# A change to a kernel

A Trainium2 kernel in Tile. Each change is traced through the code before it is run; then its result is given, and at the end why.

## The inputs

From the reference program:

~~~python
D_MODEL = 4096
BATCH = 1
SEQ = 256
DEPTH = 1
N_META = 16
ATTN_HEADS = 16
HEAD_DIM = 128
D_ATTN = ATTN_HEADS * HEAD_DIM
D_CONV = D_MODEL - D_ATTN
CONV_GROUPS = 16
CONV_WIDTH = 3
D_MIX = D_ATTN + D_CONV
D_IN = 4 * D_ATTN + 4 * D_CONV
Q_BLOCK = 128
EPS = 1e-6
kernel_name = "hymba_stickbreak_shortconv_hybrid"
_drawn_inputs = setup_inputs
def setup_inputs(seed: int = 0) -> dict:
    key = jax.random.key(seed)
    ks = jax.random.split(key, 10)
    f32 = jnp.float32
    x = jax.random.normal(ks[0], (BATCH, SEQ, D_MODEL), f32)
    meta_tokens = jax.random.normal(ks[1], (N_META, D_MODEL), f32)
    norm_g = 1.0 + 0.01 * jax.random.normal(ks[2], (DEPTH, D_MODEL), f32)
    w_in = jax.random.normal(ks[3], (DEPTH, D_MODEL, D_IN), f32) * (D_MODEL ** -0.5)
    conv_w = jax.random.normal(ks[4], (DEPTH, CONV_WIDTH, D_CONV), f32) * (CONV_WIDTH ** -0.5)
    attn_norm_g = 1.0 + 0.01 * jax.random.normal(ks[5], (DEPTH, D_ATTN), f32)
    conv_norm_g = 1.0 + 0.01 * jax.random.normal(ks[6], (DEPTH, D_CONV), f32)
    w_out = jax.random.normal(ks[7], (DEPTH, D_MIX, D_MODEL), f32) * (D_MIX ** -0.5)
    final_norm_g = 1.0 + 0.01 * jax.random.normal(ks[8], (D_MODEL,), f32)
    return {"x": x, "meta_tokens": meta_tokens, "norm_g": norm_g, "w_in": w_in,
            "conv_w": conv_w, "attn_norm_g": attn_norm_g, "conv_norm_g": conv_norm_g,
            "w_out": w_out, "final_norm_g": final_norm_g}
def setup_inputs(seed=0):
    import zlib
    import numpy as np
    out = dict(_drawn_inputs(seed))
    spreads = {}
    factors = {'norm_g': 4.176, 'attn_norm_g': 8.0, 'conv_norm_g': 8.0, 'final_norm_g': 5.659}
    for name, (base, spread) in spreads.items():
        noise = np.random.default_rng([zlib.crc32(name.encode()), seed]).standard_normal(out[name].shape)
        drawn = base * np.exp(spread * noise) if base else spread * noise
        out[name] = __import__('jax').numpy.asarray(drawn.astype(out[name].dtype))
    for name, factor in factors.items():
        out[name] = (out[name] * factor).astype(out[name].dtype)
    return out
~~~

## The kernel

This version passes the check below.

~~~python
import math
from contextlib import ExitStack
import concourse.bass as bass
import concourse.tile as tile
from concourse import mybir
from concourse._compat import with_exitstack
F32 = mybir.dt.float32
F32R = mybir.dt.float32r
I32 = mybir.dt.int32
AF = mybir.ActivationFunctionType
ALU = mybir.AluOpType
AX = mybir.AxisListType
P = 128
D = 4096
KC = D // P
SEQ = 256
META = 16
L = SEQ + META
XROW = 320
HEADS = 16
UNITS = 32
UNITS_PER = 16
GROUPS = 8
EPS = 1e-6
ZW = 416
NEG = -1.0e30
SEED = float(0x5F1FFFF9)
NA = 2.38924456
NB = 0.703952253
RS = -0.375 * NB
WARM = 10
LOADS, SPLITS, RING = 7, 4, 6
HELD = (1, 4, 7, 10, 13)
LENT = (2, 0, 5, 3, 8, 6, 11, 9, 14, 12, 15)
SJ = (2, 0, 1, 5, 3, 4, 8, 6, 7, 11, 9, 10, 14, 12, 13, 15)
BARE = (10, 13)
OUT_ORDERS = (
    (0, 1, 2, 3, 4, 5, 6, 7, 8, 12, 9, 14, 10, 15, 11, 13),
    (0, 1, 2, 3, 8, 4, 9, 5, 10, 6, 11, 7, 12, 14, 13, 15),
    (0, 1, 8, 2, 9, 3, 10, 4, 11, 5, 12, 6, 13, 7, 14, 15),
    (0, 1, 8, 2, 9, 3, 10, 4, 11, 5, 12, 6, 13, 7, 14, 15),
)
OUT_SJ = (8, 9, 10, 11, 12, 13)
MIXED = {(0, "A"): 1, (1, "B"): 2, (3, "A"): 3, (6, "B"): 4, (7, "B"): 6, (10, "A"): 5}
def hwid(g):
    return 384 if g == GROUPS + 3 else 512
def sevens(g):
    return OUT_SJ[1:3] if g == GROUPS else OUT_SJ if g > GROUPS else SJ if g else ()
def seven(g, j):
    return j in sevens(g)
def in_pieces():
    out, zone = [], []
    def pair(g, j):
        for q in "ABTU" if seven(g, j) else "AB":
            out.append((q, g, j))
    def block(u, b, kcs):
        for kc in kcs:
            out.append(("p", (u, b), kc))
    def blocks_of(g, pairs):
        return [(2 * g + u, b, kcs) for u, b in pairs for kcs in ((0, 1), (2, 3))]
    first = ((0, 0), (0, 1), (0, 2), (0, 3), (1, 0), (1, 1), (1, 2))
    last = ((1, 3),)
    for g in range(GROUPS):
        if g:
            for t in blocks_of(g - 1, last):
                block(*t)
        else:
            for j in range(KC // 2):
                pair(g, j)
                if 4 <= j < 13:
                    out.append(("x", j - 4))
        zone += [("R", g)] * (len(out) - len(zone))
        todo = blocks_of(g, first)
        for c, j in enumerate(sevens(g)):
            pair(g, j)
            if c not in BARE:
                block(*todo.pop(0))
        for t in todo:
            block(*t)
        zone += [("S", g)] * (len(out) - len(zone))
    for i, t in enumerate(blocks_of(GROUPS - 1, last)):
        block(*t)
        if i:
            out.append(("m", 0))
    zone += [("Z", GROUPS - 1)] * (len(out) - len(zone))
    return out, zone
G0, CW0, AG0, CG0, NPAR = 0, 32, 80, 96, 112
@with_exitstack
def kernel_body(ctx, tc, xt, xin, xm, par, fg, w1, w2, out):
    nc = tc.nc
    const = ctx.enter_context(tc.tile_pool(name="const", bufs=1))
    wk = ctx.enter_context(tc.tile_pool(name="wk", bufs=1))
    wp = ctx.enter_context(tc.tile_pool(name="wp", bufs=4))
    wp.tile([P, 56], F32, name="pad_w", bufs=1)
    wk.tile([P, 46], F32, name="pad_wk")
    pp = ctx.enter_context(tc.tile_pool(name="pp", bufs=1, space=bass.MemoryType.PSUM))
    dp = ctx.enter_context(tc.tile_pool(name="dp", bufs=1, space=bass.MemoryType.DRAM))
    turn = [0]
    free = [[4, 5, 6, 7]]
    hd = {}
    def bank(nm, i=None):
        if i is None:
            i = free[0][turn[0] % len(free[0])]
            turn[0] += 1
        return pp.tile([P, 512], F32, tag=f"b{i}", name=nm)
    ones = wk.tile([P, P], F32, tag="zl0", name="ones")
    nc.vector.memset(ones, 1.0 / P)
    warm = bank("warm")
    for _ in range(WARM):
        nc.tensor.matmul(out=warm[:, :P], lhsT=ones, rhs=ones, start=True, stop=True)
    pt = const.tile([P, NPAR], F32, name="pt")
    nc.sync.dma_start(out=pt, in_=par)
    pieces, zone = in_pieces()
    ends, fin, top = {}, {}, {}
    for i, p in enumerate(pieces):
        if p[0] == "p":
            ends[p[1]] = i
        elif p[0] in "ABTU":
            top[p[1]] = i
        if p[0] == "p" and zone[i][0] == "S":
            fin[p[1][0] // 2] = i
    n1 = len(pieces)
    for g in range(GROUPS, GROUPS + 4):
        for at_, j in enumerate(OUT_ORDERS[g - GROUPS]):
            for q in "ABTU" if seven(g, j) else "AB":
                pieces.append((q, g, j))
                if g == GROUPS and (at_, q) in MIXED:
                    pieces.append(("m", MIXED[at_, q]))
                if g == GROUPS + 1 and (at_, q) == (4, "A"):
                    pieces.append(("k", 6))
        fin[g] = len(pieces) - 1
    for kc in range(8):
        pieces.append(("o", 8, kc))
    n = len(pieces)
    real = [i for i, p in enumerate(pieces) if p[0] in "ABTUpo"]
    nth = {i: sum(k < i for k in real) for i in range(n)}
    where, c1, c2 = {}, 0, 0
    for i, p in enumerate(pieces):
        if p[0] in "pAB" and i < n1:
            where[i] = w1[c1]
            c1 += 1
        elif p[0] in "ABo":
            where[i] = w2[c2]
            c2 += 1
    sumd = {j: dp.tile([P, 2, 4, P], F32, name=f"sumd{j}") for j in LENT}
    mixd = [dp.tile([P, 4, SEQ], F32, name=f"mixd{g}") for g in range(GROUPS - 1)]
    ident = const.tile([P, P], F32, name="ident")
    nc.vector.memset(ident, 0.0)
    nc.gpsimd.affine_select(out=ident, in_=ident, pattern=[[-1, P]], compare_op=ALU.not_equal, fill=1.0,
                            base=0, channel_multiplier=1)
    eight = const.tile([P, META], F32, name="eight")
    nc.vector.memset(eight, 1.0)
    nc.gpsimd.affine_select(out=eight, in_=eight, pattern=[[-8, META]], compare_op=ALU.is_ge, fill=0.0,
                            base=0, channel_multiplier=1)
    nc.gpsimd.affine_select(out=eight, in_=eight, pattern=[[8, META]], compare_op=ALU.is_ge, fill=0.0,
                            base=7, channel_multiplier=-1)
    at = const.tile([P, 4 * P], F32, name="at")
    nc.vector.memset(at[:, :P], 0.0)
    a3 = const.tile([META, P], F32, name="a3")
    nc.vector.memset(a3, 0.0)
    zmask = const.tile([P, L], F32, name="zmask")
    nc.vector.memset(zmask, 0.0)
    nc.gpsimd.affine_select(out=zmask[:, L - P:], in_=zmask[:, L - P:], pattern=[[-1, P]],
                            compare_op=ALU.is_gt, fill=NEG, base=0, channel_multiplier=1)
    half = const.tile([P, 1], F32, name="half")
    nc.vector.memset(half, 0.5)
    rstd = const.tile([P, L], F32, name="rstd")
    rstd2 = const.tile([P, SEQ + 2], F32, name="rstd2")
    rt = const.tile([P, 2], F32, name="rt")
    rq = const.tile([P, 2], F32, name="rq")
    rt2 = const.tile([P, 2], F32, name="rt2")
    fac = const.tile([P, 8], F32, name="fac")
    sq9 = const.tile([P, 9], F32, name="sq9")
    def rsqrt_raw(src, n, eps, x, y, t):
        v = nc.vector
        v.tensor_scalar(out=x, in0=src, scalar1=1.0 / n, scalar2=eps, op0=ALU.mult, op1=ALU.add)
        v.tensor_scalar(out=y.bitcast(I32), in0=x.bitcast(I32), scalar1=-0.5, scalar2=SEED,
                        op0=ALU.mult, op1=ALU.add)
        v.tensor_tensor(out=t, in0=y, in1=y, op=ALU.mult)
        v.tensor_tensor(out=t, in0=t, in1=x, op=ALU.mult)
        v.scalar_tensor_tensor(out=y, in0=t, scalar=-NA, in1=y, op0=ALU.add, op1=ALU.mult)
        v.scalar_tensor_tensor(out=t, in0=y, scalar=NB * NB, in1=y, op0=ALU.mult, op1=ALU.mult)
        v.tensor_tensor(out=t, in0=t, in1=x, op=ALU.mult)
        v.scalar_tensor_tensor(out=t, in0=t, scalar=-10.0 / 3.0, in1=t, op0=ALU.add, op1=ALU.mult)
        v.scalar_tensor_tensor(out=y, in0=t, scalar=5.0, in1=y, op0=ALU.add, op1=ALU.mult)
        return y
    def small(nm):
        return [wk.tile([P, 8], F32, tag=f"sm{i}", name=f"{nm}{i}") for i in range(3)]
    xctx = ExitStack()
    xp = xctx.enter_context(tc.tile_pool(name="xp", bufs=1, side="right"))
    xs = [xp.tile([P, 4, 2, XROW], F32R, name=f"xs{j}") for j in range(8)]
    xp.tile([P, 40], F32, name="pad_x")
    sctx = ExitStack()
    sp = sctx.enter_context(tc.tile_pool(name="sp", bufs=1))
    S = {j: sp.tile([P, 2, 4, P], F32R, name=f"sum{j}") for j in HELD}
    xr = {}
    def load_x(j, parts=1):
        t = wk.tile([P, 2, L], F32, tag="cb0" if j % 2 else "cq", name=f"xr{j}")
        for i in range(parts):
            c = slice(2 * i // parts, 2 * (i + 1) // parts)
            nc.sync.dma_start(out=t[:, c, :], in_=xt[:, 2 * j + c.start:2 * j + c.stop, :])
        xr[j] = t
    def prep_x(j, parts=1):
        t = xr.pop(j)
        x = xs[j // 2][:, 2 * (j % 2):2 * (j % 2) + 2, :, :L]
        for i in range(2):
            g = pt[:, G0 + 2 * j + i:G0 + 2 * j + i + 1]
            if i or parts == 2:
                nc.vector.tensor_scalar(out=t[:, i, :], in0=t[:, i, :], scalar1=g, scalar2=None, op0=ALU.mult)
            else:
                nc.scalar.mul(out=t[:, i, :], in_=t[:, i, :], mul=g)
            if parts == 2:
                nc.scalar.copy(out=x[:, i, 0, :], in_=t[:, i, :])
                nc.vector.tensor_tensor(out=x[:, i, 1, :], in0=t[:, i, :], in1=x[:, i, 0, :].bitcast(F32), op=ALU.subtract)
        if parts == 1:
            nc.scalar.copy(out=x[:, :, 0, :], in_=t)
            nc.vector.tensor_tensor(out=x[:, :, 1, :], in0=t, in1=x[:, :, 0, :].bitcast(F32), op=ALU.subtract)
        if j in HELD:
            token_sums(S[j], t[:, :, META:], j)
    def lent(j):
        return sp.tile([P, 2, 4, P], F32R, tag="lent", name=f"lent{j}", bufs=2)
    def late_sums(j):
        x = xs[j // 2][:, 2 * (j % 2):2 * (j % 2) + 2, :, META:L].bitcast(F32)
        t = wk.tile([P, 2, SEQ], F32, tag="cb1", name=f"xt{j}")
        nc.vector.tensor_tensor(out=t, in0=x[:, :, 0], in1=x[:, :, 1], op=ALU.add)
        d = lent(j)
        f = raw_sums(t, j)
        yield 3
        nc.scalar.copy(out=d[:, 0], in_=f)
        yield 1
        nc.vector.tensor_tensor(out=d[:, 1], in0=f, in1=d[:, 0].bitcast(F32), op=ALU.subtract)
        yield 1
        nc.sync.dma_start(out=sumd[j], in_=d.bitcast(F32))
    def kept_sums(d, t, j):
        f = raw_sums(t, f"o{j}", V)
        yield 1
        nc.scalar.copy(out=d[:, 0], in_=f)
        yield 1
        nc.vector.tensor_tensor(out=d[:, 1], in0=f, in1=d[:, 0].bitcast(F32), op=ALU.subtract)
    def raw_sums(t, j, v=nc.gpsimd):
        a11, a21 = t[:, 0, :P], t[:, 0, P:]
        a12, a22 = t[:, 1, :P], t[:, 1, P:]
        f = wk.tile([P, 4, P], F32, tag="u2", name=f"sf{j}", bufs=2)
        v.tensor_tensor(out=f[:, 0, :], in0=a21, in1=a22, op=ALU.subtract)
        v.tensor_tensor(out=f[:, 2, :], in0=a11, in1=a21, op=ALU.subtract)
        v.tensor_tensor(out=f[:, 1, :], in0=f[:, 0, :], in1=a11, op=ALU.subtract)
        v.tensor_tensor(out=f[:, 3, :], in0=a12, in1=f[:, 1, :], op=ALU.add)
        return f
    def token_sums(dst, t, j):
        f = raw_sums(t, j)
        nc.scalar.copy(out=dst[:, 0], in_=f)
        nc.vector.tensor_tensor(out=dst[:, 1], in0=f, in1=dst[:, 0].bitcast(F32), op=ALU.subtract)
    mixh, mixl = [], []
    def open_mix(g0):
        if g0 == 0:
            sctx.close()
        mixp = ctx.enter_context(tc.tile_pool(name=f"mixp{g0}", bufs=1))
        mixh.extend(mixp.tile([P, 4, SEQ], F32R, name=f"mixh{g}") for g in range(g0, g0 + 4))
        mixl.extend(mixp.tile([P, 4, SEQ], F32R, name=f"mixl{g}") for g in range(g0, g0 + 4))
    raws, splits, S2 = {}, {}, {}
    def load(i):
        p = pieces[i]
        if p[0] in "TU":
            return
        if p[:2] == ("A", 0) and p[2] > 0:
            load_x(p[2])
        if p[0] == "A" and 0 < p[1] < GROUPS and p[2] in LENT and seven(*p[1:]):
            S[p[2]] = lent(p[2])
            nc.sync.dma_start(out=S[p[2]].bitcast(F32), in_=sumd[p[2]])
        t = wp.tile([P, 1024], F32, tag="raw", name=f"raw{i}", bufs=5)
        raws[i] = t
        if p[0] == "x":
            if p[1] < 8:
                r, c = divmod(p[1], 4)
                nc.sync.dma_start(out=t, in_=xin[r * P:(r + 1) * P, c * 1024:(c + 1) * 1024])
            else:
                nc.sync.dma_start(out=t[:, :512], in_=xm)
        elif p[0] in "mk":
            nc.sync.dma_start(out=t.rearrange("p (a b) -> p a b", a=4), in_=mixd[p[1]])
        elif i < 2:
            for h in range(2):
                nc.sync.dma_start(out=t[:, 512 * h:512 * h + 512], in_=where[i][:, 512 * h:512 * h + 512])
                if i == 0 and h == 0:
                    nc.sync.dma_start(out=xr[0][:, 1:, :], in_=xt[:, 1:2, :])
        else:
            w = 2 * hwid(p[1]) if p[0] in "AB" else 1024
            nc.sync.dma_start(out=t[:, :w], in_=where[i][:, :w])
    sums = {}
    def split(i):
        p = pieces[i]
        if p[:2] == ("A", 0):
            prep_x(p[2], 2 if p[2] == 0 else 1)
        parts = 2 if i < 2 else 1
        if p[0] == "x":
            t = raws.pop(i)
            w = 1024 if p[1] < 8 else 512
            nc.scalar.activation(out=t[:, :w], in_=t[:, :w], func=AF.Square, accum_out=sq9[:, p[1]:p[1] + 1])
            return
        if p[0] in "mk":
            t = raws.pop(i).rearrange("p (a b) -> p a b", a=4)
            if p[0] == "k":
                for q in range(2):
                    S2[12 + q] = wk.tile([P, 2, 4, P], F32R, tag="cb0" if q else "cq", name=f"osum{12 + q}")
                    later(now[0], kept_sums, S2[12 + q], t[:, 2 * q:2 * q + 2], 12 + q)
                return
            h, lo = mixh[p[1]], mixl[p[1]]
            nc.scalar.copy(out=h, in_=t)
            for q in range(2):
                j = 2 * p[1] + q
                if j in OUT_SJ and j < 12:
                    S2[j] = fgs["pool"].tile([P, 2, 4, P], F32R, tag=f"keep{j - 8}", name=f"osum{j}")
                    later(now[0], kept_sums, S2[j], t[:, 2 * q:2 * q + 2], j)
            return lambda: nc.vector.tensor_tensor(out=lo, in0=t, in1=h.bitcast(F32), op=ALU.subtract)
        t = sums.pop(p) if p[0] in "TU" else raws.pop(i)
        two = p[0] in "AB" and seven(p[1], p[2])
        hw = hwid(p[1]) if p[0] in "ABTU" else 512
        w = hw if two and p[0] == "B" else 2 * hw
        if n - 8 <= i < n - RING:
            h, lo = (fgs["pool"].tile([P, 1024], F32R, tag=f"keep{2 * (i - n + 8) + q}", name=f"keep{i}_{q}")
                     for q in range(2))
        else:
            h = wp.tile([P, 1024], F32R, tag="wh", name=f"wh{i}", bufs=RING)
            lo = wp.tile([P, 1024], F32R, tag="wl", name=f"wl{i}", bufs=RING)
        splits[i] = (h, lo)
        def low(c):
            nc.vector.tensor_tensor(out=lo[:, c], in0=t[:, c], in1=h[:, c].bitcast(F32), op=ALU.subtract)
        for q in range(parts):
            c = slice(q * w // parts, (q + 1) * w // parts)
            nc.scalar.copy(out=h[:, c], in_=t[:, c])
            if parts == 2:
                low(c)
        if parts == 2:
            return
        if two and p[0] == "A":
            sums[p] = t
        elif two:
            s = wp.tile([P, 1024], F32, tag="tt", name=f"t{i}", bufs=1)
            sums[("T",) + p[1:]], sums[("U",) + p[1:]] = s, t
        def rest():
            if not two or p[0] == "A":
                low(slice(0, w))
                return
            a = sums.pop(("A",) + p[1:])
            c1, c2 = slice(0, hw), slice(hw, 2 * hw)
            nc.vector.tensor_tensor(out=s[:, :2 * hw].rearrange("p (a b) -> p a b", a=2),
                                    in0=a[:, :2 * hw].rearrange("p (a b) -> p a b", a=2),
                                    in1=t[:, c2].unsqueeze(1).broadcast_to([P, 2, hw]), op=ALU.add)
            nc.vector.tensor_tensor(out=t[:, c2], in0=a[:, c2], in1=s[:, c1], op=ALU.add)
            low(c1)
            nc.vector.tensor_tensor(out=t[:, c1], in0=t[:, c1], in1=t[:, c2], op=ALU.add)
        return rest
    psum = {}
    def mm_k(ps, b, k, h, lo):
        x = xs[k // 4][:, k % 4, :, :L]
        s = 0 if b < 2 else META - 2
        o = ps[:, s:L]
        nc.tensor.matmul(out=o, lhsT=h, rhs=x[:, 0, s:], start=k == 0, stop=False)
        nc.tensor.matmul(out=o, lhsT=h, rhs=x[:, 1, s:], start=False, stop=False)
        nc.tensor.matmul(out=o, lhsT=lo, rhs=x[:, 0, s:], start=False, stop=k == KC - 1)
    def mm_p(key, j, a, h, lo):
        o = psum[key][:, :hwid(key[0])]
        last = left[key] == 1
        nc.tensor.matmul(out=o, lhsT=a[1], rhs=h, start=key not in begun, stop=False)
        begun.add(key)
        nc.tensor.matmul(out=o, lhsT=a[0], rhs=h, start=False, stop=False)
        nc.tensor.matmul(out=o, lhsT=a[0], rhs=lo, start=False, stop=last)
        left[key] -= 1
    begun, left = set(), {}
    D11, D12, D21, D22, P1, P5, P7, P6 = range(8)
    USES = {"A": (P1, D12), "B": (D11,), "T": (P5, P7), "U": (D21, P6)}
    def works(i):
        _, g, j = pieces[i]
        lo_, hi_ = slice(0, hwid(g)), slice(hwid(g), 2 * hwid(g))
        def a(t, kk):
            k = 2 * j + kk
            if g >= GROUPS:
                return [m[k // 4][:, k % 4, t * P:(t + 1) * P] for m in (mixh, mixl)]
            return [xs[k // 4][:, k % 4, q, META + t * P:META + (t + 1) * P] for q in range(2)]
        if not seven(g, j):
            return {"A": ((D11, a(0, 0), lo_), (D21, a(1, 0), lo_), (D12, a(0, 1), hi_), (D22, a(1, 1), hi_)),
                    "B": ((D11, a(0, 1), lo_), (D21, a(1, 1), lo_), (D12, a(0, 0), hi_), (D22, a(1, 0), hi_))}
        def s(q):
            t = (S2 if g >= GROUPS else S)[j]
            return [t[:, 0, q - 1], t[:, 1, q - 1]]
        return {"A": ((D12, s(4), hi_), (P1, a(0, 0), lo_)), "B": ((D11, a(0, 1), lo_),),
                "T": ((P5, s(1), lo_), (P7, s(3), hi_)), "U": ((D21, a(1, 1), lo_), (P6, s(2), hi_))}
    for q, g, j in (p for p in pieces if p[0] in "ABTU"):
        for o in USES[q] if seven(g, j) else (D11, D21, D12, D22):
            left[g, o] = left.get((g, o), 0) + 1
    def mm_in(i):
        p = pieces[i]
        if p[0] in "xmk":
            return
        wh, wl = splits.pop(i)
        if p[0] == "p":
            _, (u, b), kc = p
            if kc == 0:
                psum[u, b, "p"] = bank(f"mm{u}_{b}", block_bank(i))
            for kk in range(8):
                c = slice(kk * P, (kk + 1) * P)
                mm_k(psum[u, b, "p"], b, kc * 8 + kk, wh[:, c], wl[:, c])
            return
        for q, st, c in works(i)[p[0]]:
            key = p[1], q
            if key not in begun:
                psum[key] = bank(f"P{q}_{p[1]}", (q + 4 * p[1]) % 8)
            mm_p(key, p[2], st, wh[:, c], wl[:, c])
    def block_bank(i):
        kind, g = zone[i]
        (u, b), d = pieces[i][1], 4 * (g % 2)
        if kind == "R":
            return d + 2
        if kind == "Z":
            return d
        return d + D22 if g else (4, 5, 6, 0, 1, 2, 4)[4 * u + b]
    def spare(i):
        kind, g = zone[i] if i < n1 else ("Z", GROUPS - 1)
        d = 4 * (g % 2)
        if kind == "R":
            return [d + 3, 7 - d] if g else [7]
        if kind == "Z":
            return [d + 3, d + 1, d + 2]
        return [d + D22] if g else [7]
    tasks, now = [], [0]
    def later(at, fn, *args):
        tasks.append((at, fn, args))
    def run_tasks(i):
        while True:
            ready = [t for t in tasks if t[0] <= i]
            if not ready:
                return
            t = min(ready, key=lambda t: t[0])
            tasks.remove(t)
            g = t[2] if t[1] is None else t[1](*t[2])
            if g is not None:
                k = next(g, None)
                if k is not None:
                    tasks.append((after(i, k), None, g))
    V, A, G, T = nc.vector, nc.scalar, nc.gpsimd, nc.tensor
    def finish_stats():
        sst = wk.tile([P, 8], F32, tag="sm3", name="sst")
        V.tensor_reduce(out=sst[:, 0:1], in_=sq9[:, 0:4], axis=AX.X, op=ALU.add)
        V.tensor_reduce(out=sst[:, 1:2], in_=sq9[:, 4:8], axis=AX.X, op=ALU.add)
        V.tensor_copy(out=sst[:, 2:3], in_=sq9[:, 8:9])
        rep = wk.tile([P, 3, P], F32, tag="u2", name="rep", bufs=2)
        for i in range(3):
            V.tensor_scalar(out=rep[:, i, :], in0=ones, scalar1=sst[:, i:i + 1], scalar2=None, op0=ALU.mult)
        ss = bank("ss_x")
        T.matmul(out=ss[:, :META], lhsT=rep[:, 2, :], rhs=eight, start=True, stop=True)
        T.matmul(out=ss[:, META:META + P], lhsT=rep[:, 0, :], rhs=ident, start=True, stop=True)
        T.matmul(out=ss[:, META + P:L], lhsT=rep[:, 1, :], rhs=ident, start=True, stop=True)
        x, y, t = (wk.tile([P, L], F32, tag=q, name=f"st{q}", bufs=2 if q == "u2" else 1) for q in ("u2", "zl0", "kT1"))
        u = rsqrt_raw(ss[:, :L], 32, EPS, x, y, t)
        V.tensor_scalar(out=rstd, in0=u, scalar1=RS, scalar2=None, op0=ALU.mult)
        V.tensor_tensor(out=rstd2, in0=rstd[:, META - 2:], in1=rstd[:, META - 2:], op=ALU.mult)
        u = rsqrt_raw(sst[:, :2], D, EPS, *(q[:, :2] for q in small("rt")))
        V.tensor_scalar(out=rt, in0=u, scalar1=RS, scalar2=None, op0=ALU.mult)
        V.tensor_scalar(out=rq, in0=rt, scalar1=1.0 / math.sqrt(P), scalar2=None, op0=ALU.mult)
        V.tensor_tensor(out=rt2, in0=rt, in1=rt, op=ALU.mult)
        for q in range(4):
            V.tensor_scalar(out=fac[:, 2 * q:2 * q + 2], in0=rt if q < 2 else rt2, scalar1=RS, scalar2=None,
                            op0=ALU.mult)
    def blocks(dst, src, n, i, engines):
        d = dst.rearrange("p (c x) -> p c x", c=n)
        s = src.rearrange("p (c x) -> p c x", c=n)
        for j in range(4):
            e = engines[(i + j) % len(engines)]
            e(out=d[32 * j:32 * j + 32, :, 32 * i:32 * i + 32], in_=s[32 * i:32 * i + 32, :, 32 * j:32 * j + 32])
    cy = {}
    def k_block(u, src):
        kt = wk.tile([P, L], F32, tag=f"kT{u % 2}", name=f"kT{u}")
        V.tensor_tensor(out=kt, in0=src, in1=rstd, op=ALU.mult)
        hd[u, "k"] = kt
    def v_block(u, src, at_, at2):
        vt = wk.tile([P, 448], F32, tag="zm", name=f"vt{u}")
        G.memset(vt[:, L:L + META], 0.0)
        V.tensor_tensor(out=vt[:, :L], in0=src, in1=rstd, op=ALU.mult)
        def vtrans():
            y = wk.tile([P, 416], F32, tag="zs", name=f"yv{u}")
            V.transpose(out=y[:, :L + META], in_=vt[:, :L + META])
            later(at2, vcopies, y)
        def vcopies(y):
            vv = wk.tile([P, 2 * P], F32, tag=f"vv{u % 2}", name=f"vv{u}")
            for i, k in enumerate((0, 1, 1, 1) if u < 2 else (0, 0, "p", "U") if u % 2 else (0, 0, "p", "p")):
                if k:
                    yield k
                blocks(vv, y[:, :2 * P], 2, i, (A.copy,))
            yield 1 if u < 2 else "p" if u % 2 else "U"
            v3 = wk.tile([META, P], F32, tag=f"v3{u % 2}", name=f"v3{u}")
            for i in range(4):
                A.copy(out=v3[:, 32 * i:32 * i + 32], in_=y[32 * i:32 * i + META, 2 * P:2 * P + 32])
            hd[u, "v"] = (vv, v3)
        later(at_, vtrans)
    def c_block(u, src):
        c = wk.tile([P, SEQ + 2], F32, tag="cc", name=f"cc{u}")
        V.tensor_tensor(out=c, in0=src, in1=rstd2, op=ALU.mult)
        hd[u, "c"] = c
    def h_block(u, src, at_):
        c = hd.pop((u, "c"))
        V.tensor_tensor(out=c, in0=src, in1=c, op=ALU.mult)
        def conv():
            y = wk.tile([P, SEQ], F32, tag=f"cy{u % 2}", name=f"cy{u}")
            w = [pt[:, CW0 + 3 * u + i:CW0 + 3 * u + i + 1] for i in range(3)]
            A.mul(out=y, in_=c[:, 0:SEQ], mul=w[0])
            yield "p"
            V.scalar_tensor_tensor(out=y, in0=c[:, 1:SEQ + 1], scalar=w[1], in1=y, op0=ALU.mult, op1=ALU.add)
            V.scalar_tensor_tensor(out=y, in0=c[:, 2:SEQ + 2], scalar=w[2], in1=y, op0=ALU.mult, op1=ALU.add)
            cy[u] = y
        later(at_, conv)
    def plain_block(u, b, e):
        ps = psum.pop((u, b, "p"))
        if b == 0:
            k_block(u, ps[:, :L])
        elif b == 1:
            g = u // 2
            v_block(u, ps[:, :L], *((after(e, 1), after(e, 2)) if not g else
                                    (slot(g, 13, "U"), slot(g + 1, 0, "U") if u < 15 else slot(g, 14, "U")) if u % 2 else
                                    (slot(g, 8, "p"), slot(g, 10, "U"))))
        elif b == 2:
            c_block(u, ps[:, META - 2:L])
        else:
            h_block(u, ps[:, META - 2:L], slot(u // 2 + 1, 1, "U") if u % 2 and u < 15 else
                    slot(u // 2, 8, "U") if u % 2 == 0 and u else after(e, 1 if u else 8))
    gr = {}
    def evict(g):
        s = gr[g] = {}
        cq = s["cq"] = wk.tile([P, 2, 512], F32, tag="cq", name=f"cq{g}")
        cb = s["cb"] = wk.tile([P, 2, 512], F32, tag=f"cb{g % 2}", name=f"cb{g}")
        d11, d21, d12 = (psum.pop((g, q)) for q in (D11, D21, D12))
        if g:
            p1, p5, p7, p6 = (psum.pop((g, q)) for q in (P1, P5, P7, P6))
            A.copy(out=cq[:, 0], in_=p1)
            for o, x, y, op in ((cb[:, 0], p6, cq[:, 0], ALU.add), (cq[:, 1], p7, cb[:, 0], ALU.add),
                                (cq[:, 0], d11, cq[:, 0], ALU.add), (cb[:, 1], p5, cq[:, 1], ALU.subtract),
                                (cq[:, 1], d21, cq[:, 1], ALU.add), (cb[:, 0], p5, cb[:, 0], ALU.subtract),
                                (cb[:, 0], d12, cb[:, 0], ALU.add)):
                V.tensor_tensor(out=o, in0=x, in1=y, op=op)
        else:
            for x, o in ((d11, cq[:, 0]), (d21, cq[:, 1]), (d12, cb[:, 0]), (psum.pop((g, D22)), cb[:, 1])):
                A.copy(out=o, in_=x)
        for c, q in (("cq", "h"), ("cb", "c")):
            v = s[c].rearrange("p t (u w x) -> p t u w x", u=2, w=2)
            s[q] = v[:, :, :, 0, :], v[:, :, :, 1, :]
    def silu(g, q):
        z = gr[g][q][1]
        s = wk.tile([P, 2, 2, P], F32, tag="u2", name=f"sg{q}{g}", bufs=2)
        for t in range(2):
            A.activation(out=s[:, t], in_=z[:, t], func=AF.Sigmoid, scale=rt[:, t:t + 1])
            G.tensor_tensor(out=z[:, t], in0=z[:, t], in1=s[:, t], op=ALU.mult)
    def conv_out(g):
        bb, z = gr[g]["c"]
        for t in range(2):
            G.tensor_tensor(out=z[:, t], in0=z[:, t], in1=bb[:, t], op=ALU.mult)
            for u in range(2):
                y = cy[2 * g + u].rearrange("p (t x) -> p t x", t=2)
                G.tensor_tensor(out=z[:, t, u], in0=z[:, t, u], in1=y[:, t], op=ALU.mult)
    def squares(g, q):
        y = gr[g][q][1]
        if "ss" not in gr[g]:
            gr[g]["ss"] = wk.tile([P, 8], F32, tag="sm3", name=f"ss{g}")
        ss = gr[g]["ss"]
        j = wk.tile([P, P], F32, tag="junk", name=f"j{q}{g}")
        f = 0 if q == "h" else 4
        for t in range(2):
            if t and q == "c":
                yield "U"
            for u in range(2):
                c = f + 2 * u + t
                A.activation(out=j, in_=y[:, t, u], func=AF.Square, scale=(rt if q == "h" else rt2)[:, t:t + 1],
                             accum_out=ss[:, c:c + 1])
    def norm(g):
        ss = gr[g]["ss"]
        r = rsqrt_raw(ss, P, EPS, *small(f"n{g}_"))
        V.tensor_tensor(out=ss, in0=r, in1=fac, op=ALU.mult)
        for f, q in ((0, "h"), (4, "c")):
            if q == "h":
                yield "U"
            y = gr[g][q][1]
            for t in range(2):
                for u in range(2):
                    c = f + 2 * u + t
                    A.mul(out=y[:, t, u], in_=y[:, t, u], mul=ss[:, c:c + 1])
    def mix_t(g, q, u, o):
        y = gr[g][q][1]
        for t in range(2):
            T.transpose(out=o[:, t * P:(t + 1) * P], in_=y[:, t, u], identity=ident)
    def mix_out(g, q, us, o):
        m0 = 0 if q == "h" else 2
        gc = AG0 if q == "h" else CG0
        for i, u in enumerate(us):
            p = o[:, i * SEQ:(i + 1) * SEQ]
            gn = pt[:, gc + 2 * g + u:gc + 2 * g + u + 1]
            if g < GROUPS - 1:
                m = wk.tile([P, SEQ], F32, tag="u2", name=f"mf{q}{g}_{u}", bufs=2)
                A.mul(out=m, in_=p, mul=gn)
                A.dma_start(out=mixd[g][:, m0 + u, :], in_=m)
            else:
                h, lo = mixh[g][:, m0 + u, :], mixl[g][:, m0 + u, :]
                A.mul(out=h, in_=p, mul=gn)
                V.scalar_tensor_tensor(out=lo, in0=p, scalar=gn, in1=h.bitcast(F32), op0=ALU.mult, op1=ALU.subtract)
    def q_t(g):
        q = gr[g]["h"][0]
        o = bank(f"qT{g}", free[0][0] if g < GROUPS - 1 else free[0][2])
        for u in range(2):
            for t in range(2):
                c = (2 * u + t) * P
                T.transpose(out=o[:, c:c + P], in_=q[:, t, u], identity=ident)
        yield 1
        A.copy(out=q, in_=o.rearrange("p (u t x) -> p t u x", u=2, t=2))
    def scores(g):
        q = gr[g]["h"][0]
        z, zm, l = {}, {}, {}
        for u in range(2):
            kt = hd[2 * g + u, "k"]
            z[u] = bank(f"z{g}_{u}", free[0][u])
            T.matmul(out=z[u][:, :144], lhsT=q[:, 0, u], rhs=kt[:, :144], start=True, stop=True)
            T.matmul(out=z[u][:, 144:ZW], lhsT=q[:, 1, u], rhs=kt, start=True, stop=True)
        yield 1
        for u in range(2):
            zm[u] = (wk.tile([P, 512], F32, tag="u2", name=f"zm{g}_{u}", bufs=2) if u else
                     wk.tile([P, 448], F32, tag="zm", name=f"zm{g}_{u}"))[:, :ZW]
            l[u] = wk.tile([P, 448], F32, tag=f"zl{u}", name=f"zl{g}_{u}")[:, :ZW]
            V.scalar_tensor_tensor(out=zm[u][:, :144], in0=z[u][:, :144], scalar=rq[:, 0:1], in1=zmask[:, P:],
                                   op0=ALU.mult, op1=ALU.add)
            V.scalar_tensor_tensor(out=zm[u][:, 144:], in0=z[u][:, 144:ZW], scalar=rq[:, 1:2], in1=zmask,
                                   op0=ALU.mult, op1=ALU.add)
            A.activation(out=l[u], in_=zm[u], func=AF.Abs)
        for u in range(2):
            A.activation(out=l[u], in_=l[u], func=AF.Tanh, scale=0.5)
        yield 1
        for u in range(2):
            A.activation(out=l[u], in_=l[u], func=AF.Ln, scale=0.5, bias=half)
            gr[g]["z", u] = zm[u], l[u]
    def weights(g, u):
        zm, l = gr[g].pop(("z", u))
        s = wk.tile([P, 416], F32, tag="zs", name=f"zs{g}_{u}")
        A.activation(out=s, in_=zm, func=AF.Relu)
        yield "p"
        for c, n in ((0, 144), (144, L)):
            V.tensor_tensor_scan(out=l[:, c:c + n][:, ::-1], data0=s[:, c:c + n][:, ::-1],
                                 data1=l[:, c:c + n][:, ::-1], initial=0.0, op0=ALU.add, op1=ALU.subtract)
        V.tensor_tensor(out=s, in0=zm, in1=l, op=ALU.subtract)
        yield "p" if u else "U"
        za = wk.tile([P, 512], F32, tag="u2", name=f"za{g}_{u}", bufs=2) if u else wk.tile([P, 448], F32, tag="zm", name=f"za{g}_{u}")
        za = za[:, :448]
        G.memset(za[:, 3 * P:], 0.0)
        a = za[:, P:3 * P].rearrange("p (a b) -> p a b", a=2)
        A.activation(out=a, in_=s[:, :288].rearrange("p (a b) -> p a b", a=2)[:, :, :P], func=AF.Exp)
        A.activation(out=za[:, :P], in_=s[:, 272:400], func=AF.Exp)
        A.activation(out=za[:, 3 * P:3 * P + META], in_=s[:, P:P + META], func=AF.Exp)
        A.activation(out=za[:, 3 * P + 32:3 * P + 32 + META], in_=s[:, 400:], func=AF.Exp)
        gr[g]["za", u] = za
    def trans(g, u):
        za = gr[g].pop(("za", u))
        y = wk.tile([P, 448], F32, tag=f"zl{u}", name=f"ya{g}_{u}")
        V.transpose(out=y, in_=za)
        last = g == GROUPS - 1
        for i in range(4):
            if i != 1 and not (last and i == 3):
                yield 1 if last else "UUpU"[i]
            blocks(at[:, P:], y[:, :3 * P], 3, i, (A.copy, V.tensor_copy) if last else (A.copy,))
        A.copy(out=at[:META, P - META:P], in_=y[96:96 + META, 400:416])
        A.copy(out=a3[:, P - META:], in_=y[96:96 + META, 432:448])
    def po_mm(g, u, o):
        vv, v3 = hd[2 * g + u, "v"]
        T.matmul(out=o[:, :P], lhsT=at[:, 2 * P:3 * P], rhs=vv[:, :P], start=True, stop=False)
        T.matmul(out=o[:, :P], lhsT=at[:, :P], rhs=vv[:, P:], start=False, stop=True)
        T.matmul(out=o[:, P:SEQ], lhsT=at[:, 3 * P:], rhs=vv[:, :P], start=True, stop=False)
        T.matmul(out=o[:, P:SEQ], lhsT=at[:, P:2 * P], rhs=vv[:, P:], start=False, stop=False)
        T.matmul(out=o[:, P:SEQ], lhsT=a3, rhs=v3, start=False, stop=True)
    def po_out(g, u, o):
        gt = gr[g]["h"][1][:, :, u]
        V.tensor_tensor(out=gt, in0=o[:, :SEQ].rearrange("p (t x) -> p t x", t=2), in1=gt, op=ALU.mult)
    def conv_t(us):
        o = bank(f"ct{us[0]}")
        for n, u in enumerate(us):
            for t in range(2):
                T.transpose(out=o[:, n * SEQ + t * P:n * SEQ + (t + 1) * P], in_=cy[u][:, t * P:(t + 1) * P], identity=ident)
        yield 1
        for n, u in enumerate(us):
            A.copy(out=cy[u], in_=o[:, n * SEQ:(n + 1) * SEQ])
    def po(g, u):
        o = bank(f"po{g}_{u}")
        po_mm(g, u, o)
        yield 1
        po_out(g, u, o)
    def mix(g, q):
        o = bank(f"mx{q}{g}")
        for u in range(2):
            mix_t(g, q, u, o[:, u * SEQ:(u + 1) * SEQ])
        yield 1
        mix_out(g, q, (0, 1), o)
    def after(i, k):
        if k in ("U", "p"):
            return next((j for j in range(i + 1, min(i + 12, n1)) if pieces[j][0] == k and (k == "U" or pieces[j][2] % 2 == 0)),
                        after(i, 1))
        return real[min(nth[i] + k, len(real) - 1)]
    def slot(g, c, q="B"):
        i = pieces.index(("A", g, sevens(g)[c]))
        return i + "ABTUpq".index(q)
    def plan_group(g):
        f = fin[g]
        e = ends[2 * g + 1, 3]
        end = g == GROUPS - 1
        later(after(f, 1), silu, g, "h")
        later(after(f, 2), q_t, g)
        later(after(f, 2), silu, g, "c")
        later(after(f, 4), scores, g)
        if not end:
            at_ = lambda c, q: slot(g + 1, c, q)
            later(at_(2, "U"), weights, g, 0)
            later(at_(3, "p"), weights, g, 1)
            later(at_(3, "p"), trans, g, 0)
            later(at_(4, "B"), conv_t, (2 * g, 2 * g + 1))
            later(at_(4, "U"), conv_out, g)
            later(at_(6, "B"), po, g, 0)
            later(at_(6, "T"), trans, g, 1)
            later(at_(7, "p"), squares, g, "c")
            later(at_(8, "B"), po, g, 1)
            later(at_(9, "U"), squares, g, "h")
            later(at_(11, "p"), norm, g)
            later(at_(13, "B"), mix, g, "h")
            later(at_(13, "U"), mix, g, "c")
            return
        later(after(f, 7), weights, g, 0)
        later(after(f, 10), weights, g, 1)
        later(after(f, 10), trans, g, 0)
        later(after(e, 5), conv_t, (2 * g, 2 * g + 1))
        later(after(e, 7), conv_out, g)
        later(after(f, 13), po, g, 0)
        later(after(f, 13), trans, g, 1)
        later(after(f, 17), po, g, 1)
        later(after(f, 17), squares, g, "c")
        later(after(f, 19), squares, g, "h")
        later(after(f, 20), norm, g)
        later(after(f, 22), mix, g, "h")
        later(after(f, 23), mix, g, "c")
    res, fgs, acc, sqs = [], {}, [], []
    def open_tail():
        hd["w_out"] = True
        xctx.close()
        open_mix(4)
        tp = ctx.enter_context(tc.tile_pool(name="tp", bufs=1, side="right"))
        res.extend(tp.tile([P, D], F32, name=f"res{t}") for t in range(2))
        acc.extend(tp.tile([P, 1], F32, name=f"acc{t}") for t in range(2))
        sqs.extend(tp.tile([P, 1], F32, name=f"sq{t}") for t in range(4))
        fgs["pool"] = tp
        for q in range(4):
            tp.tile([P, 1024], F32R, tag=f"keep{q}", name=f"none{q}")
        tp.tile([P, 22], F32, name="pad_k")
    def cols(nb):
        return (nb * 512, 512) if nb < 6 else (3072 + (nb - 6) * 384, 384 if nb < 8 else 256)
    def load_res(nb):
        c, w = cols(nb)
        for t in range(2):
            nc.sync.dma_start(out=res[t][:, c:c + w], in_=xin[t * P:(t + 1) * P, c:c + w])
        if nb % 2 == 0:
            fgs["tile"] = wk.tile([P, 1024], F32, tag="cb1", name=f"fg{nb}")
        o = 512 * (nb % 2)
        f = fgs["tile"][:, o:o + w]
        nc.sync.dma_start(out=f, in_=fg[:, c:c + w].broadcast_to([P, w]))
        fgs[nb] = f
    def out_sums(g):
        c, hw = 1024 * (g - GROUPS), hwid(g)
        p1, p5, p7, p6 = (psum.pop((g, q))[:, :hw] for q in (P1, P5, P7, P6))
        (r11, r12), (r21, r22) = ([res[t][:, c + hw * q:c + hw * q + hw] for q in range(2)] for t in range(2))
        s = wk.tile([P, 512], F32, tag="u2", name=f"os{g}", bufs=2)[:, :hw]
        A.copy(out=s, in_=p1)
        V.tensor_tensor(out=r11, in0=p1, in1=r11, op=ALU.add)
        V.tensor_tensor(out=s, in0=p6, in1=s, op=ALU.add)
        V.tensor_tensor(out=r12, in0=p5, in1=r12, op=ALU.add)
        V.tensor_tensor(out=r12, in0=r12, in1=s, op=ALU.subtract)
        V.tensor_tensor(out=s, in0=p7, in1=s, op=ALU.add)
        V.tensor_tensor(out=r22, in0=p5, in1=r22, op=ALU.add)
        V.tensor_tensor(out=r21, in0=r21, in1=s, op=ALU.add)
        V.tensor_tensor(out=r22, in0=r22, in1=s, op=ALU.subtract)
    def mm_out(i, ts):
        _, nb, kc = pieces[i]
        wh, wl = splits[i]
        _, w = cols(nb)
        nm = 1024 // w
        if kc == 0:
            for t in ts:
                psum["o", nb, t] = bank(f"mo{nb}_{t}")
        for t in ts:
            for kk in range(nm):
                m = nm * kc + kk
                h = wh[:, kk * w:(kk + 1) * w]
                lo = wl[:, kk * w:(kk + 1) * w]
                o = psum["o", nb, t][:, :w]
                mh = mixh[m // 4][:, m % 4, t * P:(t + 1) * P]
                ml = mixl[m // 4][:, m % 4, t * P:(t + 1) * P]
                T.matmul(out=o, lhsT=ml, rhs=h, start=m == 0, stop=False)
                T.matmul(out=o, lhsT=mh, rhs=h, start=False, stop=False)
                T.matmul(out=o, lhsT=mh, rhs=lo, start=False, stop=m == UNITS - 1)
    def out_block(nb, t):
        c, w = cols(nb)
        r = res[t][:, c:c + w]
        y = wk.tile([P, 512], F32, tag="u2", name=f"y{nb}_{t}", bufs=2)[:, :w]
        V.tensor_tensor(out=y, in0=psum.pop(("o", nb, t))[:, :w], in1=r, op=ALU.add)
        j = bank(f"junk{nb}_{t}")[:, :w] if nb == 8 else y
        if nb < 8:
            V.tensor_tensor(out=r, in0=y, in1=fgs[nb][:, :w], op=ALU.mult)
        q = (sqs[2 * (nb % 2) + t] if nb < 8 else sqs[t]) if nb else acc[t]
        A.activation(out=j, in_=y, func=AF.Square, accum_out=q)
        if nb == 8:
            V.tensor_tensor(out=r, in0=y, in1=fgs[nb][:, :w], op=ALU.mult)
        if 0 < nb < 8:
            later(after(now[0], 2 * (nb % 2) + t + 1), add_up, nb, t, q)
    def out_blocks(g):
        nb = 2 * (g - GROUPS)
        for q, b, t in ((D11, 0, 0), (D12, 1, 0), (D21, 0, 1), (D22, 1, 1)):
            psum["o", nb + b, t] = psum.pop((g, q))
        for b in range(2):
            for t in range(2):
                out_block(nb + b, t)
    def add_up(nb, t, q):
        V.tensor_tensor(out=acc[t], in0=acc[t], in1=q, op=ALU.add)
        if nb == 7:
            V.tensor_scalar(out=acc[t], in0=acc[t], scalar1=1.0 / D, scalar2=EPS, op0=ALU.mult, op1=ALU.add)
    def finish(t):
        x, xb, y, ys, u = (const.tile([P, 1], F32, name=f"fin{t}_{i}") for i in range(5))
        v = nc.vector
        v.scalar_tensor_tensor(out=x, in0=sqs[t], scalar=1.0 / D, in1=acc[t], op0=ALU.mult, op1=ALU.add)
        v.tensor_scalar(out=y.bitcast(I32), in0=x.bitcast(I32), scalar1=-0.5, scalar2=SEED,
                        op0=ALU.mult, op1=ALU.add)
        v.tensor_scalar(out=xb, in0=x, scalar1=NB * NB, scalar2=None, op0=ALU.mult)
        v.tensor_scalar(out=u, in0=y, scalar1=y, scalar2=x, op0=ALU.mult, op1=ALU.mult)
        v.tensor_scalar(out=y, in0=u, scalar1=-NA, scalar2=y, op0=ALU.add, op1=ALU.mult)
        v.tensor_scalar(out=u, in0=y, scalar1=y, scalar2=xb, op0=ALU.mult, op1=ALU.mult)
        v.tensor_scalar(out=ys, in0=y, scalar1=RS, scalar2=None, op0=ALU.mult)
        v.tensor_scalar(out=u, in0=u, scalar1=-10.0 / 3.0, scalar2=u, op0=ALU.add, op1=ALU.mult)
        v.tensor_scalar(out=u, in0=u, scalar1=5.0, scalar2=ys, op0=ALU.add, op1=ALU.mult)
        c = 0
        for w, eng in ((256, v), (512, nc.scalar), (1024, v), (1024, nc.scalar), (1280, v)):
            r = res[t][:, c:c + w]
            if eng is v:
                v.tensor_scalar(out=r, in0=r, scalar1=u, scalar2=None, op0=ALU.mult)
            else:
                nc.scalar.mul(out=r, in_=r, mul=u)
            nc.sync.dma_start(out=out[t * P:(t + 1) * P, c:c + w], in_=r)
            c += w
    load_x0 = wk.tile([P, 2, L], F32, tag="cq", name="xr0")
    nc.sync.dma_start(out=load_x0[:, :1, :], in_=xt[:, :1, :])
    xr[0] = load_x0
    loaded, halved = 0, 0
    for g in range(GROUPS):
        plan_group(g)
    for q, j in enumerate(LENT):
        later(after(top[0], 12 * q // 5 + 1), late_sums, j)
    tasks.sort(key=lambda t: t[0])
    later(top[0], finish_stats)
    rest = []
    def lows():
        while rest:
            rest.pop(0)()
    for i in range(1 - SPLITS, n):
        ahead = min(4, max(0, i - (n - 16) + 5))
        while loaded < min(i + LOADS + ahead + 1, n):
            load(loaded)
            loaded += 1
        until = min(i + SPLITS + ahead + 1, n)
        if i == top[0] + 1:
            fixed = ExitStack()
            fixed.enter_context(tc.manual_schedule())
        if i == n - 8:
            fixed.close()
        now[0] = i
        p = pieces[max(i, 0)]
        if i >= 0:
            if "all" not in hd:
                free[0] = spare(i)
            if i < n1 or p[0] in "ABTUmk":
                mm_in(i)
        while halved < until:
            lows()
            r = split(halved)
            halved += 1
            if r:
                rest.append(r)
        if i <= top[0]:
            lows()
        if i < 0:
            continue
        if i < n1:
            if p[0] == "p" and p[2] == 3:
                later(i + 1, plain_block, *p[1], i)
            if i in top.values():
                later(i + 1, evict, p[1])
                if p[1] == GROUPS - 1:
                    open_mix(0)
            if i == n1 - 1:
                open_tail()
        elif p[0] in "ABTUmk":
            g = p[1]
            if p[0] == "U" and p[2] == sevens(g)[-1]:
                later(i + 1, out_sums, g)
            for q, j in enumerate((9, 14) if g == GROUPS else (10, 6)):
                if p[0] == "B" and p[2] == j:
                    load_res(2 * (g - GROUPS) + q)
            if i == fin[g]:
                later(i + 1, out_blocks, g)
        elif p[0] == "o":
            if "all" not in hd:
                hd["all"], turn[0], free[0] = True, 0, list(range(8))
            _, nb, kc = p
            final = nb == 8
            mm_out(i, (0,) if final else (0, 1))
            if kc == 3:
                load_res(nb)
            if kc == 7:
                for t in (0,) if final else (0, 1):
                    out_block(nb, t)
        run_tasks(i)
        lows()
    assert not tasks
    finish(0)
    for i in range(n - 8, n):
        mm_out(i, (1,))
    out_block(8, 1)
    finish(1)
def _w1(w_in, np):
    w = w_in.reshape(KC, P, 8, HEADS, P).transpose(2, 3, 1, 0, 4)
    q, k, v, g, b, c, h, z = w
    kinds = (k, v, c, h)
    out = []
    for p in in_pieces()[0]:
        if p[0] in "AB":
            us = 2 * p[1], 2 * p[1] + 1
            n1 = [t[u] for u in us for t in (q, g)]
            n2 = [t[u] for u in us for t in (b, z)]
            k1, k2 = (2 * p[2], 2 * p[2] + 1)[::1 if p[0] == "A" else -1]
            out.append(np.concatenate([t[:, k1] for t in n1] + [t[:, k2] for t in n2], axis=1))
        elif p[0] == "p":
            (u, kind), kc = p[1:]
            out.append(kinds[kind][u][:, 8 * kc:8 * kc + 8].reshape(P, 1024))
    return np.ascontiguousarray(np.stack(out))
def kernel(**inputs):
    import numpy as np
    import concourse.bacc as bacc
    from concourse.bass_utils import run_bass_kernel_spmd
    x = np.ascontiguousarray(np.asarray(inputs["x"])[0])
    meta = np.asarray(inputs["meta_tokens"])
    w_in = np.asarray(inputs["w_in"])[0]
    w_out = np.asarray(inputs["w_out"])[0]
    xt = np.concatenate([meta, x], axis=0).T.reshape(KC, P, L).transpose(1, 0, 2)
    w1 = _w1(w_in, np)
    w = w_out.reshape(2, GROUPS, 2, P, D).transpose(1, 0, 2, 3, 4).reshape(UNITS, P, D)
    out = []
    for c in range(0, 4096, 1024):
        hw = hwid(GROUPS + c // 1024)
        for j in OUT_ORDERS[c // 1024]:
            m1, m2 = w[2 * j], w[2 * j + 1]
            for a, b in ((m1, m2), (m2, m1)):
                t = np.zeros((P, 1024), w.dtype)
                t[:, :2 * hw] = np.concatenate([a[:, c:c + hw], b[:, c + hw:c + 2 * hw]], axis=1)
                out.append(t)
    thin = w[:, :, 3840:].reshape(8, 4, P, 256).transpose(0, 2, 1, 3).reshape(8, P, 1024)
    w2 = np.concatenate([np.stack(out), thin], axis=0)
    par = np.concatenate([
        np.asarray(inputs["norm_g"])[0].reshape(KC, P).T,
        np.asarray(inputs["conv_w"])[0].reshape(3, HEADS, P).transpose(2, 1, 0).reshape(P, 48),
        np.asarray(inputs["attn_norm_g"])[0].reshape(HEADS, P).T,
        np.asarray(inputs["conv_norm_g"])[0].reshape(HEADS, P).T,
    ], axis=1)
    arrays = {
        "xt": np.ascontiguousarray(xt),
        "xin": x,
        "xm": np.ascontiguousarray(meta.reshape(P, 512)),
        "par": np.ascontiguousarray(par),
        "fg": np.ascontiguousarray(np.asarray(inputs["final_norm_g"]).reshape(1, D)),
        "w1": w1,
        "w2": w2,
    }
    nc = bacc.Bacc("TRN2", target_bir_lowering=False, num_devices=1, dynamic_dma_scratch_size=256)
    args = [nc.dram_tensor(n, a.shape, mybir.dt.from_np(a.dtype), kind="ExternalInput").ap()
            for n, a in arrays.items()]
    o = nc.dram_tensor("out", (SEQ, D), F32, kind="ExternalOutput").ap()
    with tile.TileContext(nc) as tc:
        kernel_body(tc, *args, o)
    r = run_bass_kernel_spmd(nc, [arrays], core_ids=[0])
    return r.results[0]["out"].reshape(1, SEQ, D)
~~~

## The check

Each version is built for the chip and then run in the instruction-level simulator with its race detector on. The run must end, and the outputs must be finite and agree with the reference within bounds. A version can fail by a data race, a semaphore race, a deadlock, NaN or inf, wrong values, a read of memory that it has not written, or a refusal by the build. The simulator fills memory that was never written with NaN and refuses most reads of bytes that still belong to an earlier tile. Tile gives a tile its slot at its first write; tiles of one tag take their slots in the order in which the code first writes them, while other ready work may be reordered; a deadlock over slots is found when the kernel is built.

## Change 1, to the kernel above

~~~diff
--- before.py
+++ after.py
@@ -435,7 +435,7 @@
             if g is not None:
                 k = next(g, None)
                 if k is not None:
-                    tasks.append((after(i, k), None, g))
+                    tasks.append((after(i, k) if k else i, None, g))
     V, A, G, T = nc.vector, nc.scalar, nc.gpsimd, nc.tensor
     def finish_stats():
         sst = wk.tile([P, 8], F32, tag="sm3", name="sst")
@@ -485,7 +485,7 @@
                 if k:
                     yield k
                 blocks(vv, y[:, :2 * P], 2, i, (A.copy,))
-            yield 1 if u < 2 else "p" if u % 2 else "U"
+            yield 1 if u < 2 else 0 if u % 2 else "p"
             v3 = wk.tile([META, P], F32, tag=f"v3{u % 2}", name=f"v3{u}")
             for i in range(4):
                 A.copy(out=v3[:, 32 * i:32 * i + 32], in_=y[32 * i:32 * i + META, 2 * P:2 * P + 32])
@@ -514,13 +514,13 @@
         elif b == 1:
             g = u // 2
             v_block(u, ps[:, :L], *((after(e, 1), after(e, 2)) if not g else
-                                    (slot(g, 13, "U"), slot(g + 1, 0, "U") if u < 15 else slot(g, 14, "U")) if u % 2 else
-                                    (slot(g, 8, "p"), slot(g, 10, "U"))))
+                                    ((slot(g, 14, "p"), slot(g + 1, 1, "U")) if u < 15 else (slot(g, 13, "U"), slot(g, 14, "U"))) if u % 2 else
+                                    (slot(g, 8, "p"), slot(g, 9, "U"))))
         elif b == 2:
             c_block(u, ps[:, META - 2:L])
         else:
-            h_block(u, ps[:, META - 2:L], slot(u // 2 + 1, 1, "U") if u % 2 and u < 15 else
-                    slot(u // 2, 8, "U") if u % 2 == 0 and u else after(e, 1 if u else 8))
+            h_block(u, ps[:, META - 2:L], slot(u // 2 + 1, 0, "p") if u % 2 and u < 15 else
+                    slot(u // 2, 11, "U") if u % 2 == 0 and u else after(e, 1 if u else 8))
     gr = {}
     def evict(g):
         s = gr[g] = {}
@@ -562,8 +562,6 @@
         j = wk.tile([P, P], F32, tag="junk", name=f"j{q}{g}")
         f = 0 if q == "h" else 4
         for t in range(2):
-            if t and q == "c":
-                yield "U"
             for u in range(2):
                 c = f + 2 * u + t
                 A.activation(out=j, in_=y[:, t, u], func=AF.Square, scale=(rt if q == "h" else rt2)[:, t:t + 1],
@@ -627,7 +625,7 @@
             A.activation(out=l[u], in_=zm[u], func=AF.Abs)
         for u in range(2):
             A.activation(out=l[u], in_=l[u], func=AF.Tanh, scale=0.5)
-        yield 1
+        yield 1 if g == GROUPS - 1 else "U"
         for u in range(2):
             A.activation(out=l[u], in_=l[u], func=AF.Ln, scale=0.5, bias=half)
             gr[g]["z", u] = zm[u], l[u]
@@ -715,10 +713,10 @@
             later(at_(4, "U"), conv_out, g)
             later(at_(6, "B"), po, g, 0)
             later(at_(6, "T"), trans, g, 1)
-            later(at_(7, "p"), squares, g, "c")
+            later(at_(7, "U"), squares, g, "c")
             later(at_(8, "B"), po, g, 1)
-            later(at_(9, "U"), squares, g, "h")
-            later(at_(11, "p"), norm, g)
+            later(at_(8, "U"), squares, g, "h")
+            later(at_(9, "p"), norm, g)
             later(at_(13, "B"), mix, g, "h")
             later(at_(13, "U"), mix, g, "c")
             return
~~~

### Trace

1. The hunks, in diff order.
 - `run_tasks`: a yielded 0 re-queues the generator at the current `i`.
 - `vcopies`: the last yield (before the `v3` copies, which read `y`, tag `zs`) becomes 0 for odd u and "p" for even u.
 - `v_block` times: odd u<15 moves to `(slot(g,14,"p"), slot(g+1,1,"U"))`; u=15 to (13,U),(14,U); even u copies start at (9,U). Tags `zm`, `zs`, `vv*`, `v3*`.
 - `h_block`: the conv moves to (0,p) of the next group for odd u<15 and to (11,U) for even u>0. Tags `cc`, `cy*`.
 - `squares`: the inner yield goes. Tags `junk`, `sm3`.
 - `scores`: the Ln step moves to the next "U". Tags `zl*`.
 - `plan_group`: squares and norm move earlier. No new shape, bank or semaphore.

2. Layout of zone S for a group g≥1. For each c the pieces are A,B,T,U and then two p pieces, except c=10 and c=13 (`BARE`). The 14 half blocks fall as: k of the even head at c=0,1; v at 2,3; c at 4,5; h at 6,7; k of the odd head at 8,9; v at 11,12; c at 14,15. The odd head's h block is the R zone of g+1. `slot(g,14,"p")` therefore does name a p piece.

3. Does `squares` still work without its yield? It is now a plain function returning None, and `if g is not None` accepts that. Group g's squares "c" run at (7,U), after `conv_out` at (4,U). `po(g,1)` starts at (8,B) and its `po_out` runs at (8,T), so squares "h" at (8,U) sees the product. `norm` at (9,p) follows both; its scaling comes at (10,U), before `mix` at (13,B). All eight columns of `ss` are written first. Closed.

4. Do the moved convs meet their users? Even u>0: h runs at A of c=8, the conv at (11,U) and (11,p). The next `cc` tile is the odd `c_block` after c=15. Tag `cy0` was last read by `conv_out` of g-1 at (4,U). Odd u<15: (0,p) and (1,p) of g+1, with `conv_t` at (4,B) there. Closed by these positions.

5. `scores` for g<7: it starts at `after(f,4)`, the last R piece; Abs and Tanh run one piece later at A of c=0; Ln then lands at (0,U). `weights(g,0)` at (2,U) needs `gr[g]["z",u]`, which (0,U) sets. Group 7 keeps 1. Closed.

6. Tag `zm` (one buffer): za of head 0 is written at (3,U) and read by `trans` at (3,p). The even vt is written at A of c=4 and read at (8,p). The odd vt is written at A of c=13 and read at (14,p). The next zm tile comes from `scores(g)` after f. The order is clean.

7. Tag `zs` (wk pool, bufs=1), even u first: yv is written at (8,p). The copies run at (9,U) for i=0,1, at (9,p) for i=2, and at (11,p) for i=3 because c=10 is bare (ten pieces ahead, inside the window of 11). The `v3` copies come at (12,p). The odd yv is first written at (14,p), or at (13,U) for u=15. Closed; u=15 ends at (15,U), before `weights(7,0)` at f+7.

8. Tag `zs`, odd u=3, 5, ..., 13. Take u=3, g=1. yv3 is written at `slot(1,14,"p")`. `vcopies` starts at `slot(2,1,"U")`, and its list for odd u is `(0, 0, "p", "U")`. Blocks i=0,1 run at (1,U). "p" gives (1,p), where i=2 runs. "U" gives the next U piece, which is (2,U), where i=3 runs. The new yield 0 puts the `v3` copies at (2,U) as well. Before the change the start was (0,U), so i=3 ran at (1,U) and `v3` at (1,p).
 The question is who else touches `zs` at (2,U) of group 2. `later(at_(2, "U"), weights, g, 0)` for g=1 is exactly `slot(2,2,"U")`, and `weights` opens with `s = wk.tile([P, 416], F32, tag="zs", ...)` and `A.activation(out=s, in_=zm, func=AF.Relu)`.

9. Which of the two is traced first? `run_tasks` picks `min(ready, key=lambda t: t[0])`. Both times equal the index of (2,U), and Python's `min` returns the first in list order on a tie. `weights` was put in `tasks` by `plan_group` before the main loop; the continuation of `vcopies` was appended at (1,p). `weights(1,0)` therefore comes first: Relu into `s`, then a yield. Only then does the generator resume with `blocks(vv, y, ..., 3, (A.copy,))`, four scalar copies reading yv3, and through the zero yield four more copies into `v3`.
 A similar tie existed before at (13,U), but there the even continuation had been appended before the odd `vtrans`, so the reader came first. The tie here has the opposite order.

10. What follows for the slot? The first write of `s` needs the only `zs` buffer. yv3 holds it until its last reader, the eight `A.copy` instructions traced after the Relu. All are on ScalarE. From `top[0] + 1` to n-8 the code is inside `tc.manual_schedule()`, so the written order is the order on the engine; the Trainium skill's PSUM page states that ScalarE's queue is strict FIFO. The Relu waits for the release of yv3, the release waits for the copies, and the copies sit behind the Relu. Could the copies be moved ahead of it? They depend on no result of `weights`, so a free scheduler could do that, but this region is the one whose schedule is fixed by hand. The cycle stands on that reading.

11. Remaining places: `vv1` and `v31` of u=3 are needed by `po(1,1)` at (8,B), later than (2,U), and their previous readers lie a group back. u=1 keeps its `after(e, ...)` times and finishes well before (2,U). Nothing fails sooner.

12. Forecast: a wait cycle over the single `zs` slot at (2,U) of group 2, between the Relu of `weights(1,0)` and the remaining copies of yv3, found when the kernel is built. It repeats for each odd head from 3 to 13. The residual doubt is only whether the builder would reorder within the manual region; the other moves close.

Verdict before the run: it deadlocks (chance of passing: 7 in 100).

### Result

The version deadlocked.

~~~text
DeadlockException: Deadlock detected!
Tile za1_0_4536 (needed by I-4537, InstMemset from kernel.py::644) is waiting for a slot of tag 'zm' of pool 'wk' (bufs=1); all of that tag's slots are held by zm1_0_4133.
Tile zs1_0_4414 (needed by I-4415, InstActivation from kernel.py::635) is waiting for a slot of tag 'zs' of pool 'wk' (bufs=1); all of that tag's slots are held by yv3_3822.
Tile raw197_4524 (needed by I-4525, InstDMACopy from kernel.py::287) is waiting for a slot of tag 'raw' of pool 'wp' (bufs=5); all of that tag's slots are held by raw188_4371, raw191_4402, raw192_4429, raw193_4465, raw194_4495.
If the tiles on a line above must be live at the same time, raise bufs= for their tag or give some of them another tag.
  line 977, in kernel: with tile.TileContext(nc) as tc:
~~~

## Trying a fix

Steps 8 to 10 found it: `zs1_0_4414` is the Relu output of `weights(1,0)`, `yv3_3822` the holder with copies still behind it. The `zm` and `raw` lines likely follow. Drawing odd block i=3 into (1,"p") frees `zs` before (2,"U") and keeps the later start.

~~~diff
--- before.py
+++ after.py
@@ -482,5 +482,5 @@
         def vcopies(y):
             vv = wk.tile([P, 2 * P], F32, tag=f"vv{u % 2}", name=f"vv{u}")
-            for i, k in enumerate((0, 1, 1, 1) if u < 2 else (0, 0, "p", "U") if u % 2 else (0, 0, "p", "p")):
+            for i, k in enumerate((0, 1, 1, 1) if u < 2 else (0, 0, "p", 0) if u % 2 else (0, 0, "p", "p")):
                 if k:
                     yield k
~~~

For odd heads 3 to 13, blocks 0 and 1 run at (1,"U"), blocks 2 and 3 and the `v3` copies at (1,"p"), all written before the Relu at (2,"U"). Head 15 finishes at (14,"p"). Both `vv1` and `v31` were last read at (8,"B") of the group before, so their slots are free. No tile or byte is added. What remains is a second wait hidden by the first, for instance over `u2` or `cc`; the recounted positions show none. Chance of passing: 90 in 100.

The patched version passed the check.

The run confirms the wait over `zs` gone and no second fault over `u2` or `cc`; the patched version was not run on a chip. The patch cures the fault and keeps the later start, but gives up the spacing: twelve scalar copies now stand at (1,"p"), and head 15, which had no clash, bunches likewise. "of the group before" fails for head 15: its last (8,"B") read is in group 7 itself.

## Why change 1 failed

The rule is that a one-buffer tag passes on only after the old tile's last reader, and that a first write traced ahead of a reader on the same engine, in a region of fixed order, can never start. The single buffer comes from the pool's `bufs=1`, and the fixed order from `manual_schedule`.

Before the change the start at (0,"U") ended the copies of each odd head from 3 to 13 at (1,"p"), one piece group ahead of `weights`.

On a chip. The build stops while the instructions are being ordered, so no program exists and nothing reaches a chip.

The trace in hindsight. Steps 8 to 10 decided it and hold: the shared piece, the tie won by `weights`, and the eight copies queued behind the Relu. Step 1 lists u=15 among the moved `v_block` times, but the diff leaves it at (13,U) and (14,U), where it already was; nothing rests on that. Step 2 puts the odd head's h block in the R zone of g+1 for every g from 1; for group 7 there is no such zone and the block falls in zone Z, on which nothing rests either.

The doubt in steps 10 and 12, whether the builder would move the copies ahead inside the manual region, is settled by the deadlock: it did not. Step 12's repetition for odd heads up to 13 follows from the code, but the message shows only u=3. The trace named no second fault, and the patched version showed none.

To carry over. When a change moves generator tasks that share a one-slot tag, list each piece where the old tile's last reader and the new tile's first writer fall, and resolve equal times by the order in which the tasks entered the list, since in a fixed schedule a first write traced before a reader of the old tile on the same engine closes a cycle.
